# A change to a kernel

A Trainium2 kernel in Tile. Each change is traced through the code before it is run; then its result is given, and at the end why.

## The inputs

From the reference program:

~~~python
D_MODEL = 1024
BATCH = 1
SEQ = 512
DEPTH = 2
CTX_LEN = 256
GRID_W = 64
EPS = 1e-6
N_MOD = 6
N_HEADS = 8
N_KV_HEADS = 2
GQA_GROUP = N_HEADS // N_KV_HEADS
HEAD_DIM = 64
WINDOW = 128
ATTN_BLOCK = 128
ATTN_W = N_HEADS * HEAD_DIM
KV_W = N_KV_HEADS * HEAD_DIM
ROPE_BASE = 10000.0
ROPE_FREQS = HEAD_DIM // 4
POOL_SIZES = (2, 4, 8, 16)
POOL_GROUP_W = 64
POOL_W = len(POOL_SIZES) * POOL_GROUP_W
SGU_CHUNK = 128
SGU_GROUPS = 4
SGU_W = 256
SGU_GROUP_W = SGU_W // SGU_GROUPS
N_BRANCH = 3
Q_OFF = 0
K_OFF = Q_OFF + ATTN_W
V_OFF = K_OFF + KV_W
POOL_OFF = V_OFF + KV_W
SGU_U_OFF = POOL_OFF + POOL_W
SGU_V_OFF = SGU_U_OFF + SGU_W
GATE_OFF = SGU_V_OFF + SGU_W
IN_W = GATE_OFF + N_BRANCH * D_MODEL
PEER_HEADS = 8
PEER_KEYS = 128
PEER_EXPERTS = PEER_KEYS * PEER_KEYS
PEER_KEY_DIM = 256
PEER_HALF = PEER_KEY_DIM // 2
PEER_TOPK = 16
PEER_BLOCK = 128
kernel_name = "hybrid_dit_window_attn_pool_sgu_peer"
_drawn_inputs = setup_inputs
def setup_inputs(seed: int = 0) -> dict:
    key = jax.random.key(seed)
    ks = jax.random.split(key, 24)
    nrm = jax.random.normal
    f32 = jnp.float32
    L, D = DEPTH, D_MODEL
    return {
        "x": nrm(ks[0], (BATCH, SEQ, D), f32),
        "c": nrm(ks[1], (BATCH, D), f32),
        "ctx": nrm(ks[2], (BATCH, CTX_LEN, D), f32),
        "c_ctx": nrm(ks[3], (D,), f32),
        "w_mod": nrm(ks[4], (L, D, N_MOD * D), f32) * (0.5 * D ** -0.5),
        "b_mod": 0.02 * nrm(ks[5], (L, N_MOD * D), f32),
        "g_mix": 1.0 + 0.02 * nrm(ks[6], (L, D), f32),
        "g_ffn": 1.0 + 0.02 * nrm(ks[7], (L, D), f32),
        "w_in": nrm(ks[8], (L, D, IN_W), f32) * D ** -0.5,
        "attn_sink": 0.5 * nrm(ks[9], (L, N_HEADS), f32),
        "pool_w": nrm(ks[10], (L, len(POOL_SIZES), POOL_GROUP_W, POOL_GROUP_W), f32) * POOL_GROUP_W ** -0.5,
        "pool_scale": 1.0 + 0.02 * nrm(ks[11], (L, POOL_W), f32),
        "sgu_w": nrm(ks[12], (L, SGU_GROUPS, SGU_CHUNK, SGU_CHUNK), f32) * SGU_CHUNK ** -0.5,
        "sgu_b": 1.0 + 0.02 * nrm(ks[13], (L, SGU_GROUPS, SGU_CHUNK), f32),
        "w_br_attn": nrm(ks[14], (L, ATTN_W, D), f32) * ATTN_W ** -0.5,
        "w_br_pool": nrm(ks[15], (L, POOL_W, D), f32) * POOL_W ** -0.5,
        "w_br_sgu": nrm(ks[16], (L, SGU_W, D), f32) * SGU_W ** -0.5,
        "w_out": nrm(ks[17], (L, D, D), f32) * D ** -0.5,
        "peer_wq": nrm(ks[18], (L, D, PEER_HEADS * PEER_KEY_DIM), f32) * D ** -0.5,
        "peer_subkeys": nrm(ks[19], (L, PEER_HEADS, 2, PEER_KEYS, PEER_HALF), f32) * PEER_HALF ** -0.5,
        "peer_u": nrm(ks[20], (L, PEER_EXPERTS, D), f32) * D ** -0.5,
        "peer_v": 0.5 * nrm(ks[21], (L, PEER_EXPERTS, D), f32),
        "g_final": 1.0 + 0.02 * nrm(ks[22], (D,), f32),
    }
def setup_inputs(seed=0):
    import zlib
    import numpy as np
    out = dict(_drawn_inputs(seed))
    spreads = {}
    factors = {'g_mix': 4.432,
     'g_ffn': 25.352,
     'attn_sink': 8.0,
     'pool_scale': 5.971,
     'sgu_b': 19.228,
     'g_final': 8.028}
    for name, (base, spread) in spreads.items():
        noise = np.random.default_rng([zlib.crc32(name.encode()), seed]).standard_normal(out[name].shape)
        drawn = base * np.exp(spread * noise) if base else spread * noise
        out[name] = jnp.asarray(drawn.astype(out[name].dtype))
    for name, factor in factors.items():
        out[name] = (out[name] * factor).astype(out[name].dtype)
    return out
~~~

## The kernel

This version passes the check below. Parts that the changes do not touch are left out, as marked.

~~~python
from contextlib import ExitStack
import numpy as np
import concourse.bass as bass
import concourse.tile as tile
from concourse import mybir
from concourse._compat import with_exitstack
F32 = mybir.dt.float32
F32R = mybir.dt.float32r
F16 = mybir.dt.float16
I32 = mybir.dt.int32
U32 = mybir.dt.uint32
AF = mybir.ActivationFunctionType
ALU = mybir.AluOpType
AX = mybir.AxisListType
PSUM = bass.MemoryType.PSUM
DRAM = bass.MemoryType.DRAM
P = 128
D = 1024
NCH = D // P
SEQ = 512
CTX = 256
DEPTH = 2
EPS = 1e-6
NEG = -1e30
FLOW = -3.0e38
NM = 48
NEXP = P * P
SHUF = [(i + 16) % 32 for i in range(32)]
SLOTS = 128
NCAND = 136
GT = 32
GI = 4
GATHERED = (0, 96)
BRANCHES = ((1, "wbrP", 2), (2, "wbrS", 2), (0, "wbrA", 4))
RESIDENT = (28, 36)
RAW = (3, 5)
VRAW = ((5, 2), (5, 3))
class Background:
    def __init__(self):
        self.jobs = []
        self.busy = False
        self.in_order = False
    def add(self, gen, rate):
        job = [gen, rate, 0.0]
        self.jobs.append(job)
        return job
    def step(self, job):
        self.busy = True
        if next(job[0], self) is self:
            self.jobs.remove(job)
        self.busy = False
    def tick(self):
        if self.busy:
            return
        for job in list(self.jobs):
            job[2] += job[1]
            while job[2] >= 1.0 and job in self.jobs:
                job[2] -= 1.0
                self.step(job)
    def drain(self, job):
        while job in self.jobs:
            self.step(job)
@with_exitstack
def tile_backbone(ctx: ExitStack, tc: tile.TileContext, A, out, dbg=None):
    nc = tc.nc
    pe, dve, act, pool, sp = nc.tensor, nc.vector, nc.scalar, nc.gpsimd, nc.sync
    cp = ctx.enter_context(tc.tile_pool(name="const", bufs=1))
    dr = ctx.enter_context(tc.tile_pool(name="scratch", bufs=1, space=DRAM))
    bg = Background()
    A["vf"] = A["v"].rearrange("l i j d -> (l i j) d")
    def const(name, shape, dt, src):
        t = cp.tile(shape, dt, name=name)
        sp.dma_start(t, src)
        return t
    ident = const("ident", [P, P], F32, A["k_ident"])
    identR = cp.tile([P, P], F32R, name="identR")
    dve.tensor_copy(identR, ident)
    mask = cp.tile([P, 384], F32R, name="mask")
    with tc.tile_pool(name="tmp", bufs=1) as tmp:
        mask32 = tmp.tile([P, 384], F32, name="mask32")
        sp.dma_start(mask32, A["k_mask"])
        dve.tensor_copy(mask, mask32)
    io2 = cp.tile([P, P, 2], F16, name="io2")
    pool.iota(io2, pattern=[[1, P], [0, 2]], base=0, channel_multiplier=0, allow_small_or_imprecise_dtypes=True)
    io8 = cp.tile([P, 16, 8], F16, name="io8")
    pool.iota(io8, pattern=[[1, 16], [0, 8]], base=0, channel_multiplier=0, allow_small_or_imprecise_dtypes=True)
    ones = cp.tile([P, P], F32, name="ones")
    dve.memset(ones, 1.0)
    xT = cp.tile([P, NCH, SEQ], F32, name="xT")
    kcz = cp.tile([P, 2, 2, CTX], F32R, name="kcz")
    dve.memset(kcz.rearrange("p a b t -> p (a b t)").bitcast(F32), 0.0)
    vc = cp.tile([P, 2, P], F32, name="vc")
    gains = const("gains", [P, 5, NCH], F32, A["gains"])
    mod = [cp.tile([P, 2, NM], F32, name=f"mod{l}") for l in range(DEPTH)]
    bm = const("bm", [P, DEPTH, NM], F32, A["bmod"])
    cD = dr.tile([P, NCH, CTX], F32, name="cD")
    ctx_right = ExitStack()
    def load_silu(pl):
        silu = pl.tile([P, 2, D], F32, name="silu", tag="silu", bufs=1)
        sp.dma_start(silu, bass.AP(tensor=A["cond"].tensor, offset=A["cond"].offset, ap=[[0, P], [1, 2 * D]]))
        act.activation(silu, silu, AF.Silu)
        return silu
    def mod_load(pl, l, o, bufs):
        w = pl.tile([P, D], F32, name="wm", tag="wm", bufs=bufs)
        sp.dma_start(w, A["wmodT"][l, o])
        return w
    def mod_col(pl, silu, l, o, w, cd):
        j = pl.tile([P, D], F32, name="mj", tag="mj", bufs=1)
        dve.tensor_tensor_reduce(out=j, in0=w, in1=silu[:, cd], op0=ALU.mult, op1=ALU.add, scale=1.0,
                                 scalar=bm[:, l, o:o + 1], accum_out=mod[l][:, cd, o:o + 1])
    def mod_finish(l, cd, part):
        m = mod[l][:, cd]
        if part == 1:
            dve.scalar_tensor_tensor(m[:, 8:16], m[:, 8:16], 1.0, gains[:, l], op0=ALU.add, op1=ALU.mult)
        else:
            dve.tensor_scalar(m[:, 16:24], m[:, 16:24], 0.5, None, op0=ALU.mult)
            dve.scalar_tensor_tensor(m[:, 32:40], m[:, 32:40], 1.0, gains[:, 2 + l], op0=ALU.add, op1=ALU.mult)
    def mods_pe(pl, ps, l, conds):
        for g in range(16):
            o = 16 + 2 * g
            w = pl.tile([P, NCH, 256], F32, name="wmn", tag="wmn", bufs=1)
            sp.dma_start(w, A["wmodN"][g])
            p = ps.tile([P, 256], F32, name="pmod", tag="mm")
            for c in range(NCH):
                pe.matmul(p[:2], conds[:, c], w[:, c], start=c == 0, stop=c == NCH - 1)
            r = pl.tile([2, 256], F32, name="rmod", tag="rmod", bufs=2)
            act.copy(r, p[:2])
            yield
            t = ps.tile([P, 2, 2], F32, name="tmod", tag="po", bufs=1)
            for k in range(2):
                pe.transpose(t[:, k], r[:, k * P:(k + 1) * P], ident[:2, :2])
            dve.tensor_tensor(mod[l][:, :, o:o + 2], t.rearrange("p k c -> p c k"),
                              bm[:, l:l + 1, o:o + 2].to_broadcast([P, 2, 2]), op=ALU.add)
            yield
        for cd in range(2):
            mod_finish(l, cd, 2)
    def mods_dve(pl, silu):
        for o in range(8, 16):
            mod_col(pl, silu, 0, o, mod_load(pl, 0, o, 5), 0)
            yield
        mod_finish(0, 0, 1)
        for o in range(NM):
            conds = (1, 0) if o < 16 else (0,)
            w = mod_load(pl, 1, o, 5)
            for cd in conds:
                mod_col(pl, silu, 1, o, w, cd)
                yield
            if o in (15, 47):
                for cd in conds:
                    mod_finish(1, cd, 1 if o == 15 else 2)
    turn = [0.0, 0.5]
    rawp = [None, 0, 0]
    def raw_pool(es, bufs, parts=2):
        rawp[:] = [es.enter_context(tc.tile_pool(name="wr", bufs=1)), bufs, parts]
    def sub_engine():
        turn[0] += turn[1]
        if turn[0] >= 1.0:
            turn[0] -= 1.0
            return dve
        return pool
    def load_split(src, n, own):
        raw = rawp[0].tile([P, n], F32, name="wraw", tag="wraw", bufs=rawp[1])
        sp.dma_start(raw, src)
        hp_, bufs = (own, 1) if own else (rawp[0], rawp[2])
        hi = hp_.tile([P, n], F32R, name="whi", tag="whi", bufs=bufs)
        lo = hp_.tile([P, n], F32R, name="wlo", tag="wlo", bufs=bufs)
        act.copy(hi, raw)
        sub_engine().tensor_tensor(lo, raw, hi.bitcast(F32), op=ALU.subtract)
        return hi, lo
    class Weights:
        def __init__(self, srcs, ahead=1, own=None):
            self.srcs = list(srcs)
            self.own = own
            self.ready = [load_split(*self.srcs.pop(0), own) for _ in range(ahead)]
        def take(self):
            if self.srcs:
                self.ready.append(load_split(*self.srcs.pop(0), self.own))
            got = self.ready.pop(0)
            bg.tick()
            return got
    def split(hi, lo, src):
        act.copy(hi, src)
        dve.tensor_tensor(lo, src, hi.bitcast(F32), op=ALU.subtract)
    def mm3(ps, wh, wl, xh, xl):
        n = len(wh)
        for i in range(n):
            pe.matmul(ps, wh[i], xh[i], start=i == 0, stop=False)
            pe.matmul(ps, wh[i], xl[i], start=False, stop=False)
        for i in range(n):
            pe.matmul(ps, wl[i], xh[i], start=False, stop=i == n - 1)
    def chunks(t, n=NCH, w=P):
        return [t[:, i * w:(i + 1) * w] for i in range(n)]
    def rsqrt(v, wk, n):
        r = wk.tile([P, n], F32, name="nr", tag="nr", bufs=2)
        t = wk.tile([P, n], F32, name="nt", tag="nt", bufs=2)
        dve.tensor_scalar(t.bitcast(I32), v.bitcast(I32), 1, None, op0=ALU.arith_shift_right)
        dve.tensor_scalar(r.bitcast(I32), t.bitcast(I32), -1.0, float(0x5F3759DF), op0=ALU.mult, op1=ALU.add)
        for _ in range(4):
            dve.scalar_tensor_tensor(t, r, -0.5, r, op0=ALU.mult, op1=ALU.mult)
            dve.tensor_tensor(t, t, v, op=ALU.mult)
            dve.scalar_tensor_tensor(r, t, 1.5, r, op0=ALU.add, op1=ALU.mult)
        return r
    def rstd_bc(x, T, wk, ps, nt):
        nb = T // P
        gram = ps.tile([P, nb, P], F32, name="ngram", tag="mm")
        v = wk.tile([P, nb], F32, name="nv", tag="nv", bufs=1)
        for c in range(NCH):
            for b in range(nb):
                s = x[c][:, b * P:(b + 1) * P]
                pe.matmul(gram[:, b], s, s, start=c == 0 and b == 0, stop=c == NCH - 1 and b == nb - 1)
        for b in range(nb):
            j = wk.tile([P, P], F32, name="nj", tag="nj", bufs=1)
            dve.tensor_tensor_reduce(out=j, in0=gram[:, b], in1=ident, op0=ALU.mult, op1=ALU.add, scale=1.0 / D,
                                     scalar=EPS, accum_out=v[:, b:b + 1])
        r = rsqrt(v, wk, nb)
        dg = wk.tile([P, nb, P], F32, name="ndg", tag="at", bufs=nt)
        for b in range(nb):
            dve.tensor_scalar(dg[:, b], ident, r[:, b:b + 1], None, op0=ALU.mult)
        bc = ps.tile([P, T], F32, name="nbc", tag="mm")
        pe.matmul(bc, ones, dg.rearrange("p b t -> p (b t)"), start=True, stop=True)
        return bc
    def modulate(x, T, m, base, hp, wk, ps, nt, into=None):
        bc = rstd_bc(x, T, wk, ps, nt)
        h = None
        if into is None:
            h = hp.tile([P, 2, NCH, T], F32R, name="h", tag="h", bufs=1)
            into = parts(h)
        for c in range(NCH):
            t = wk.tile([P, T], F32, name="nx", tag="at", bufs=nt)
            dve.scalar_tensor_tensor(t, x[c], m[:, base + 8 + c:base + 9 + c], bc, op0=ALU.mult, op1=ALU.mult)
            sh = m[:, base + c:base + c + 1]
            act.activation(into[0][c], t, AF.Identity, bias=sh)
            dve.scalar_tensor_tensor(into[1][c], t, sh, into[0][c].bitcast(F32), op0=ALU.add, op1=ALU.subtract)
        return h
    def parts(h):
        return [h[:, 0, c] for c in range(NCH)], [h[:, 1, c] for c in range(NCH)]
    def proj(ps, ws, hh, hl, T):
        wh, wl = ws.take()
        p = ps.tile([P, T], F32, name="pj", tag="mm")
        mm3(p, chunks(wh), chunks(wl), hh, hl)
        return p
    def zero_padded(kz, src):
        for k in range(2):
            r = slice(64 * k, 64 * k + 64)
            split(kz[r, k, 0], kz[r, k, 1], src[r])
    def values(ps, l, hh, hl, nb, vN, gv):
        nv = P if gv is None else 384
        pt = []
        for _ in range(nb // 2):
            pc = ps.tile([P, 1024], F32, name="pvv", tag="pc", bufs=2)
            pt += [pc[:, :nv], pc[:, 512:512 + nv]]
        for c2 in range(NCH // 2):
            cc = slice(2 * c2, 2 * c2 + 2)
            raw = rawp[0].tile([P, 2, nv], F32, name="wvr", tag="wraw", bufs=rawp[1])
            sp.dma_start(raw, A["wvs"][l][:, cc, :nv])
            wh = rawp[0].tile([P, 2, nv], F32R, name="wvh", tag="whi", bufs=rawp[2])
            wl = rawp[0].tile([P, 2, nv], F32R, name="wvl", tag="wlo", bufs=rawp[2])
            split(wh, wl, raw)
            for k in range(2):
                c = 2 * c2 + k
                for b in range(nb):
                    s = slice(b * P, (b + 1) * P)
                    pe.matmul(pt[b], hh[c][:, s], wh[:, k], start=c == 0, stop=False)
                    pe.matmul(pt[b], hl[c][:, s], wh[:, k], start=False, stop=False)
                    pe.matmul(pt[b], hh[c][:, s], wl[:, k], start=False, stop=c == NCH - 1)
        for b in range(nb):
            act.copy(vN[:, b], pt[b][:, :P])
            if gv is not None:
                act.activation(gv[:, b], pt[b][:, P:], AF.Gelu_apprx_tanh)
    def ctx_keys_values(l, x, pl, ps, nt):
        into = [pl.tile([P, NCH, CTX], F32R, name="hc", tag=tg) for tg in ("yp", "yF")]
        hh, hl = [[t[:, c] for c in range(NCH)] for t in into]
        modulate(x, CTX, mod[l][:, 1], 0, None, pl, ps, nt, into=(hh, hl))
        kc = pl.tile([P, CTX], F32, name="kc", tag="rs", bufs=2)
        act.copy(kc, proj(ps, Weights([(A["winT"][l, 0], D)]), hh, hl, CTX))
        zero_padded(kcz, kc)
        values(ps, l, hh, hl, 2, vc, None)
    def mixer(l, x, lat, start=None, clear=None, before_attention=None, after_attention=None, finish=None):
        T = SEQ if lat else CTX
        nb = T // P
        m = mod[l][:, 0 if lat else 1]
        with ExitStack() as es:
            raw_pool(es, 3, 2 if lat else 3)
            pl = es.enter_context(tc.tile_pool(name="mx", bufs=1))
            ps = es.enter_context(tc.tile_pool(name="mps", bufs=3, space=PSUM))
            NAT = 4
            h = modulate([x[:, c] for c in range(NCH)], T, m, 0, pl, pl, ps, NAT)
            hh, hl = parts(h)
            if start is not None:
                start(pl, ps)
            def wbr(br, wn, nk):
                return [s_ for o in range(NCH) for s_ in ((A["winT"][l, 9 + br * NCH + o], D), (A[wn][l, o], nk * P))]
            ws = Weights([(A["winT"][l, o], D) for o in (7, 8, 5, 6)] + wbr(*BRANCHES[0]) + [(A["winT"][l, 0], D)]
                         + [s_ for g in range(4) for s_ in [(A["winT"][l, 1 + g], D)] + wbr(*BRANCHES[1])[4 * g:4 * g + 4]]
                         + wbr(*BRANCHES[2])
                         + [(A["wout"][l, o], D) for o in range(NCH)])
            vN = pl.tile([P, nb, P], F32, name="vN") if lat else vc
            uv = pl.tile([P, 2, 2 * T], F32, name="uv", tag="yF")
# ... lines 299 to 301 left out
            for i in range(2):
                act.activation(u[:, i], proj(ps, ws, hh, hl, T), AF.Gelu_apprx_tanh)
            vs = pl.tile([P, nb], F32, name="vs")
            for b in range(nb):
                j = pl.tile([P, 256], F32, name="vj", tag="rs", bufs=2)
# ... lines 307 to 312 left out
            sw = pl.tile([P, 4, P], F32, name="sw")
            sp.dma_start(sw, A["sguT"][l])
            sb = pl.tile([P, 2, P], F32, name="sb")
            for i in range(2):
                for k in range(2):
                    sp.dma_start(sb[64 * k:64 * k + 64, i], bass.AP(
                        tensor=A["sgub"].tensor, offset=A["sgub"].offset + (l * 4 + 2 * i + k) * P, ap=[[0, 64], [1, P]]))
            ys = pl.tile([P, 2, 2, T], F32R, name="ys", tag="ys")
            for i in range(2):
                p = ps.tile([P, nb, P], F32, name="pm", tag="mm")
                for b in range(nb):
                    for k in range(2):
                        g = 2 * i + k
                        pe.matmul(p[64 * k:64 * k + 64, b], gv[:, b, 64 * g:64 * g + 64], sw[:, g], start=True, stop=True)
                t = pl.tile([P, T], F32, name="yt", tag="tt", bufs=3)
                dve.tensor_tensor(t.rearrange("p (b q) -> p b q", b=nb), p, sb[:, i:i + 1].to_broadcast([P, nb, P]), op=ALU.add)
                dve.tensor_tensor(t, t, u[:, i], op=ALU.mult)
                split(ys[:, 0, i], ys[:, 1, i], t)
            pw = pl.tile([P, 2, P], F32, name="pw")
            dve.memset(pw, 0.0)
            for i in range(2):
                for k in range(2):
                    sp.dma_start(pw[64 * k:64 * k + 64, i, 64 * k:64 * k + 64], A["poolw"][l, 2 * i + k])
            psc = pl.tile([P, 2], F32, name="psc")
            sp.dma_start(psc, A["pscale"][l])
            yp = pl.tile([P, 2, 2, T], F32R, name="yp", tag="yp")
            W = T + 16
            for i in range(2):
                z = pl.tile([P, W], F32, name="z", tag="at", bufs=NAT)
                pool.memset(z[:, :8], 0.0)
                pool.memset(z[:, 8 + T:], 0.0)
                act.copy(z[:, 8:8 + T], proj(ps, ws, hh, hl, T))
                inv = pl.tile([P, T], F32, name="inv", tag="rs", bufs=2)
                sp.dma_start(inv, A["k_invl" if lat else "k_invc"][:, i])
                prev, s = z, 1
                for lev in range(2 * i + 2):
                    nxt = pl.tile([P, W], F32, name="zw", tag="at", bufs=NAT)
# ... lines 350 to 359 left out
                        pool.memset(nxt[part, W - q:W], 0.0)
                        pool.tensor_tensor(nxt[part, q:W - q], prev[part, 0:W - 2 * q], prev[part, 2 * q:W], op=ALU.add)
                    prev, s = nxt, 2 * s
                d = pl.tile([P, T], F32, name="pd", tag="tt", bufs=3)
                pool.tensor_tensor(d, prev[:, 8:8 + T], inv, op=ALU.mult)
                pool.tensor_tensor(d, d, z[:, 8:8 + T], op=ALU.subtract)
                p = ps.tile([P, T], F32, name="pp", tag="mm")
                pe.matmul(p, pw[:, i], d, start=True, stop=True)
                t = pl.tile([P, T], F32, name="pt", tag="tt", bufs=3)
                act.mul(t, p, psc[:, i:i + 1])
                split(yp[:, 0, i], yp[:, 1, i], t)
            mg = pl.tile([P, NCH, T], F32, name="mg", tag="mg", bufs=1)
            def branch(br, wn, nk):
                if br == 0:
                    yh = pl.tile([P, 4, T], F32R, name="yh", tag="yp")
                    yl = pl.tile([P, 4, T], F32R, name="yl", tag="ys")
                    for k in range(4):
                        split(yh[:, k], yl[:, k], yF[:, k])
                    y = [yh[:, k] for k in range(4)], [yl[:, k] for k in range(4)]
                else:
                    yy = yp if br == 1 else ys
                    y = [yy[:, 0, k] for k in range(2)], [yy[:, 1, k] for k in range(2)]
                for o in range(NCH):
                    pg = proj(ps, ws, hh, hl, T)
                    th = pl.tile([P, T], F32, name="th", tag="tt", bufs=3)
                    act.activation(th, pg, AF.Tanh, scale=0.5)
                    wh, wl = ws.take()
                    pb = ps.tile([P, T], F32, name="pb", tag="mm")
                    mm3(pb, chunks(wh, nk), chunks(wl, nk), *y)
                    if br == 1:
                        dve.scalar_tensor_tensor(mg[:, o], th, 1.0, pb, op0=ALU.add, op1=ALU.mult)
                    else:
                        t = pl.tile([P, T], F32, name="mt", tag="tt", bufs=3)
                        dve.scalar_tensor_tensor(t, th, 1.0, pb, op0=ALU.add, op1=ALU.mult)
                        pool.tensor_tensor(mg[:, o], mg[:, o], t, op=ALU.add)
                    yield
            def whole(steps):
                for _ in steps:
                    pass
            whole(branch(*BRANCHES[0]))
            second = branch(*BRANCHES[1])
            if clear is not None:
                clear()
            at = es.enter_context(tc.tile_pool(name="att", bufs=1))
            if lat:
                cos = at.tile([P, T], F32, name="cos")
                sp.dma_start(cos, A["k_cos"])
                sin = at.tile([P, T], F32, name="sin")
                sp.dma_start(sin, A["k_sin"])
            def rope(t):
                s = pl.tile([P, T], F32, name="rs", tag="rs", bufs=2)
                dve.stream_shuffle(s, t, SHUF)
                pool.tensor_tensor(s, s, sin, op=ALU.mult)
                dve.tensor_tensor(t, t, cos, op=ALU.mult)
                dve.tensor_tensor(t, t, s, op=ALU.add)
            kT = at.tile([P, T], F32, name="kT", tag="qT", bufs=2)
            act.copy(kT, proj(ps, ws, hh, hl, T))
            if lat:
                rope(kT)
                kz = at.tile([P, 2, 2, T], F32R, name="kz")
                dve.memset(kz.rearrange("p a b t -> p (a b t)").bitcast(F32), 0.0)
                zero_padded(kz, kT)
            else:
                zero_padded(kcz, kT)
            if before_attention is not None:
                before_attention(pl, at, ps, NAT)
            sk = at.tile([P, 8], F32, name="sk")
            sp.dma_start(sk, bass.AP(tensor=A["sink"].tensor, offset=A["sink"].offset + l * 8, ap=[[0, P], [1, 8]]))
            nsk = at.tile([P, 8], F32, name="nsk")
            dve.tensor_scalar(nsk, sk, -1.0, None, op0=ALU.mult)
            yF = pl.tile([P, 4, T], F32, name="yF", tag="yF")
            for g in range(4):
                q = at.tile([P, T], F32, name="qT", tag="qT", bufs=2)
                act.mul(q, proj(ps, ws, hh, hl, T), 0.125)
                if lat:
                    rope(q)
                qs2 = at.tile([P, 2, T], F32R, name="qs2", tag="qs2", bufs=2)
                split(qs2[:, 0], qs2[:, 1], q)
                po = ps.tile([P, T], F32, name="po", tag="po", bufs=1)
                for b in range(nb):
                    if (g * nb + b) % (nb // 2) == 0:
                        next(second)
                    qs = slice(b * P, (b + 1) * P)
                    b0, b1 = (max(b - 1, 0), min(b + 2, nb)) if lat else (0, 0)
                    nw = (b1 - b0) * P
                    mo = (b0 - b + 1) * P
                    segs = [(vN, j, (j - b0) * P) for j in range(b0, b1)] + [(vc, j, nw + j * P) for j in range(2)]
                    pr = []
                    for kv in range(2):
                        hd = 4 * kv + g
                        s = pl.tile([P, nw + CTX], F32, name="s", tag="at", bufs=NAT)
                        st = at.tile([P, 4], F32, name="st", tag="st", bufs=6)
                        pc = ps.tile([P, 1024], F32, name="pc", tag="pc", bufs=2)
                        def scores(o, kz_, last):
                            pe.matmul(o, qs2[:, 0, qs], kz_[:, 0], start=True, stop=False)
                            pe.matmul(o, qs2[:, 0, qs], kz_[:, 1], start=False, stop=False)
                            pe.matmul(o, qs2[:, 1, qs], kz_[:, 0], start=False, stop=last)
                        if lat:
                            pw_ = pc[:, 512 - nw:512]
                            scores(pw_, kz[:, kv, :, b0 * P:b1 * P], False)
                            pe.matmul(pw_, identR, mask[:, mo:mo + nw], start=False, stop=True)
                        scores(pc[:, 512:512 + CTX], kcz[:, kv], True)
                        sc = pc[:, 512 - nw:512 + CTX]
                        dve.tensor_reduce(st[:, 0:1], sc, axis=AX.X, op=ALU.max, negate=True)
                        dve.tensor_tensor(st[:, 0:1], st[:, 0:1], nsk[:, hd:hd + 1], op=ALU.min)
                        act.activation(s, sc, AF.Exp, bias=st[:, 0:1], accum_out=st[:, 1:2])
                        act.activation(st[:, 2:3], sk[:, hd:hd + 1], AF.Exp, bias=st[:, 0:1])
                        dve.tensor_tensor(st[:, 1:2], st[:, 1:2], st[:, 2:3], op=ALU.add)
                        dve.reciprocal(st[:, 1:2], st[:, 1:2])
                        dg = at.tile([P, P], F32, name="dg", tag="dg", bufs=4)
                        dve.tensor_scalar(dg, ident, st[:, 1:2], None, op0=ALU.mult)
                        pr.append((s, dg))
                    for n0 in range(0, len(segs), 2):
                        sg = segs[n0:n0 + 2]
                        pt = ps.tile([P, 2, 2, P], F32, name="ptp", tag="mm")
# ... lines 475 to 478 left out
                        sT = pl.tile([P, 2, 2, P], F32, name="sT", tag="rs", bufs=2)
# ... lines 480 to 489 left out
            mr = pl.tile([P, 2, NCH, T], F32R, name="mr", tag="h")
# ... lines 491 to 493 left out
            for o in range(NCH):
                wh, wl = ws.take()
                p = ps.tile([P, T], F32, name="pw_", tag="mm")
# ... lines 497 to 500 left out
    def retrieval(pk, ps, l, h, T, R, sc, nsc, own=None):
        nb = T // P
        hh, hl = parts(h)
        R += [dict(sf=pk.tile([P, 2, 16, 8], F16, name=f"sf{b}"), ts=pk.tile([P, 16, 8], F32, name=f"ts{b}"),
                  tp=pk.tile([P, 16, 8], U32, name=f"tp{b}"), si=pk.tile([P, 2, 16, 8], U32, name=f"si{b}")) for b in range(nb)]
        ws = Weights([(A["wq"][l, n], D) for n in range(16)], 0, own)
        for hd in range(8):
            sbk = pk.tile([P, 2, P], F32, name="sbk", tag="sbk", bufs=2)
            sp.dma_start(sbk, A["subk"][l][:, 2 * hd:2 * hd + 2])
            sv = [pk.tile([P, 2, 16], F32, name="sv", tag=f"sv{b}", bufs=2) for b in range(nb)]
            for p_ in range(2):
                wh, wl = ws.take()
                pq = ps.tile([P, T], F32, name="pq", tag="mm")
                mm3(pq, chunks(wh), chunks(wl), hh, hl)
                q = pk.tile([P, T], F32, name="q", tag="q", bufs=2)
                act.copy(q, pq)
                s = ps.tile([P, nb, P], F32, name="sc", tag=sc, bufs=nsc)
                for b in range(nb):
                    pe.matmul(s[:, b], q[:, b * P:(b + 1) * P], sbk[:, p_], start=True, stop=True)
                for b in range(nb):
                    s2 = pk.tile([P, P], F32, name="s2", tag="s2", bufs=2)
                    si = R[b]["si"][:, p_, :, hd]
                    v = sv[b][:, p_]
                    dve.max(v[:, 0:8], s[:, b])
                    dve.max_index(si[:, 0:8], v[:, 0:8], s[:, b])
                    dve.match_replace(s2, in_to_replace=v[:, 0:8], in_values=s[:, b], imm_value=FLOW)
                    dve.max(v[:, 8:16], s2)
                    dve.max_index(si[:, 8:16], v[:, 8:16], s2)
                if p_ == 0:
                    yield
            for b in range(nb):
                cand = pk.tile([P, NCAND], F32, name="cand", tag="cand", bufs=2)
                v1, v2 = sv[b][:, 0], sv[b][:, 1]
                dve.tensor_tensor(cand[:, :P].rearrange("p (a b) -> p a b", a=8),
                                  v1[:, 0:8].unsqueeze(2).to_broadcast([P, 8, 16]),
                                  v2[:, None, :].to_broadcast([P, 8, 16]), op=ALU.add)
                dve.tensor_scalar(cand[:, P:], v1[:, 8:16], v2[:, 0:1], None, op0=ALU.add)
                c2 = pk.tile([P, NCAND], F32, name="c2", tag="c2", bufs=2)
                ts, tp = R[b]["ts"][:, :, hd], R[b]["tp"][:, :, hd]
                dve.max(ts[:, 0:8], cand)
                dve.max_index(tp[:, 0:8], ts[:, 0:8], cand)
                dve.match_replace(c2, in_to_replace=ts[:, 0:8], in_values=cand, imm_value=FLOW)
                dve.max(ts[:, 8:16], c2)
                dve.max_index(tp[:, 8:16], ts[:, 8:16], c2)
            yield
    def experts(pk, r, nk=16):
        def sm(name, dt=F32, bufs=1):
            return pk.tile([P, SLOTS], dt, name=name, tag=name, bufs=bufs)
# ... lines 549 to 561 left out
        for n, (pos, nm) in enumerate(((a_, "ri"), (b_, "rj"))):
            t = sm(nm)
            for k0 in range(0, 16, nk):
                ks = slice(k0, k0 + nk)
                oh = pk.tile([P, nk, 16, 8], F16, name="loh", tag="loh", bufs=1)
# ... lines 567 to 577 left out
        z = pk.tile([P, 8], F32, name="zz", tag="zz", bufs=2)
# ... lines 579 to 582 left out
    gp = ctx.enter_context(tc.tile_pool(name="gat", bufs=1))
    g4 = [None]
    NG4 = 4
    def gather_prepare(pk, ps, l, r, h, t0, n, slot, nk=16):
        ri, rj, e = experts(pk, r, nk)
        b = dict(n=n, t0=t0, hN=gp.tile([P, D], F32, name="hN", tag=f"hN{slot}"),
                 idx=gp.tile([P, SLOTS], I32, name="idx", tag=f"idx{slot}"),
                 gate=gp.tile([P, SLOTS], F32, name="gate", tag=f"gate{slot}"), dots=gp.tile([P, SLOTS], F32, name="dots", tag="dots"))
        f = pk.tile([P, SLOTS], F32, name="f", tag="hf", bufs=1)
# ... lines 592 to 594 left out
        for half in range(2):
            pt = ps.tile([P, 4, P], F32, name="ph", tag="mm")
# ... lines 597 to 602 left out
    def gather(blocks):
        def rows(table, b, s):
            g = g4[0].tile([P, D], F32, name="g4", tag="g4", bufs=NG4)[:b["n"]]
            pool.indirect_dma_start(out=g, out_offset=None, in_=A[table],
                                    in_offset=bass.IndirectOffsetOnAxis(ap=b["idx"][:b["n"], s:s + 1], axis=0))
            return g
        lag = NG4 - 2
        for b in blocks:
            hN, dots, gate = (b[k][:b["n"]] for k in ("hN", "dots", "gate"))
            for table in ("u", "vf"):
                got = [rows(table, b, s) for s in range(lag)]
                for s in range(SLOTS):
                    if s + lag < SLOTS:
                        got.append(rows(table, b, s + lag))
                    g = got.pop(0)
                    w = gate[:, s:s + 1]
                    if table == "u":
                        ins = dve.tensor_tensor_reduce(out=g, in0=g, in1=hN, op0=ALU.mult, op1=ALU.add, scale=1.0, scalar=0.0,
                                                 accum_out=dots[:, s:s + 1])
                    elif s == 0:
                        ins = dve.tensor_scalar(hN, g, w, None, op0=ALU.mult)
                    else:
                        ins = dve.scalar_tensor_tensor(hN, g, w, hN, op0=ALU.mult, op1=ALU.add)
                    if bg.in_order:
                        tc.keep_in_program_order(ins)
                    yield
                if table == "u":
                    act.activation(dots, dots, AF.Gelu_apprx_tanh)
                    dve.tensor_tensor(gate, dots, gate, op=ALU.mult)
    def gather_add(ps, tag, x, b, m):
        n, t0 = b["n"], b["t0"]
        for half in range(2):
            pt = ps.tile([P, 4, P], F32, name="ga", tag=tag)
            for k in range(4):
                pe.transpose(pt[:, k, :n], b["hN"][:n, (4 * half + k) * P:(4 * half + k + 1) * P], ident[:n, :n])
            for k in range(4):
                c = 4 * half + k
                xs = x[c][:, t0:t0 + n]
                dve.scalar_tensor_tensor(xs, pt[:, k, :n], m[:, 40 + c:41 + c], xs, op0=ALU.mult, op1=ALU.add)
    def peer(l, rates):
        n_g = GATHERED[l]
        T = SEQ - n_g
        x, m = xT, mod[l][:, 0]
        gd = dr.tile([T // GT, P // GI, P, GI, GT], F32, name=f"gd{l}")
        ad = dr.tile([P, P, T], F32, name=f"ad{l}")
# ... lines 648 to 650 left out
        def pace(r):
            for job in bg.jobs:
                job[1] = r
        pace(rates[0])
        kept = {}
        with ExitStack() as es:
            pl = es.enter_context(tc.tile_pool(name="px", bufs=1))
            ps = es.enter_context(tc.tile_pool(name="pps", bufs=3, space=PSUM))
            with tc.tile_pool(name="pn", bufs=1) as pn:
                h = modulate([x[:, c] for c in range(NCH)], SEQ, m, 24, pl, pn, ps, 4)
            hh, hl = ([a[:, n_g:] for a in hs] for hs in parts(h))
            cols = pl.tile([P, 4, SEQ], F16, name="cols")
            def activations(ws, a):
                wh, wl = ws.take()
                pa = ps.tile([P, T], F32, name="pa", tag="mm")
                mm3(pa, chunks(wh), chunks(wl), hh, hl)
                act.activation(a, pa, AF.Gelu_apprx_tanh)
            with tc.tile_pool(name="pk", bufs=1) as pk, tc.tile_pool(name="pu", bufs=1) as pu, ExitStack() as er:
                raw_pool(er, RAW[0], 3)
                ws = Weights([(A["uT"][l, i], D) for i in range(spilled)])
                def gates(b, res):
                    pt = ps.tile([P, 3, P], F32, name="ptr", tag="sc", bufs=3)
# ... lines 673 to 676 left out
                    gf = pk.tile([P, P], F32, name="gf", tag="lf", bufs=1)
# ... lines 678 to 681 left out
                    for t0 in range(max(b * P, n_g), (b + 1) * P, 8):
                        td = t0 - n_g
                        if td % GT == 0:
                            gs = pu.tile([P, P, GT], F32, name="gs", tag="gs", bufs=2)
                        def oh(nm):
                            return pu.tile([P, 4, P, 2], F16, name=nm, tag=nm, bufs=2)
                        def col(n):
                            return cols[:, n, t0:t0 + 8].rearrange("p (a b) -> p a b", b=2)[:, :, None, :].to_broadcast([P, 4, P, 2])
# ... lines 690 to 695 left out
                        for q in range(2):
                            pg = ps.tile([P, 4, P], F32, name="pg", tag="pg", bufs=2)
# ... lines 698 to 706 left out
                def front():
                    R = []
# ... lines 709 to 721 left out
                for i in range(spilled):
                    a = pu.tile([P, T], F32, name="a", tag="a", bufs=2)
                    activations(ws, a)
                    act.dma_start(ad[i], a)
                    if i == 40:
                        pace_ = [j for j in bg.jobs if j is not fj]
                        for j in pace_:
                            j[1] = rates[1]
                bg.drain(fj)
            ar = ctx_right.enter_context(tc.tile_pool(name=f"ar{l}", bufs=1, side="right"))
            with ExitStack() as er:
# ... lines 733 to 735 left out
                for i in range(spilled, P):
                    kept[i] = ar.tile([P, T], F32, name=f"a{i}")
                    activations(ws, kept[i])
        with tc.tile_pool(name="vx", bufs=2) as vx, tc.tile_pool(name="vps", bufs=1, space=PSUM) as ps, ExitStack() as er:
            raw_pool(er, *VRAW[l])
            pace(rates[3])
            acc = [ps.tile([P, T], F32, name=f"acc{c}") for c in range(NCH)]
# ... lines 743 to 745 left out
            def weighted(n):
                i = order[n]
                if n % GI == 0:
                    g[0] = vx.tile([P, T // GT, GI, GT], F32, name="g", tag="g")
                    sp.dma_start(g[0], gd[:, i // GI].rearrange("t p i s -> p t i s"))
                if i in kept:
                    a = kept[i]
                else:
                    a = vx.tile([P, T], F32, name="a2", tag="a2", bufs=3)
                    sp.dma_start(a, ad[i])
                w = vx.tile([P, T], F32, name="w", tag="w")
                dve.tensor_tensor(w.rearrange("p (t s) -> p t s", s=GT), a.rearrange("p (t s) -> p t s", s=GT),
                                  g[0][:, :, i % GI], op=ALU.mult)
                ah = vx.tile([P, T], F32R, name="ah", tag="ah", bufs=3)
                al = vx.tile([P, T], F32R, name="al", tag="al", bufs=3)
                split(ah, al, w)
                return ah, al
            ready = weighted(0)
            for n in range(P):
# ... lines 765 to 768 left out
                for c in range(NCH):
                    s = slice(c * P, (c + 1) * P)
                    pe.matmul(acc[c], wh[:, s], ah, start=n == 0, stop=False)
                    pe.matmul(acc[c], wh[:, s], al, start=False, stop=False)
                    pe.matmul(acc[c], wl[:, s], ah, start=False, stop=n == P - 1)
            for c in range(NCH):
                dve.scalar_tensor_tensor(x[:, c, n_g:], acc[c], m[:, 40 + c:41 + c], x[:, c, n_g:], op0=ALU.mult, op1=ALU.add)
            for job in own:
                bg.drain(job)
        ctx_right.close()
        if blocks:
            with tc.tile_pool(name="aps", bufs=2, space=PSUM) as ps:
                for b in blocks:
                    gather_add(ps, "mm", [x[:, c] for c in range(NCH)], b, m)
    cblocks = []
    right = ExitStack()
    hp = right.enter_context(tc.tile_pool(name="hc", bufs=1, side="right"))
    cx = ExitStack()
    cxp = cx.enter_context(tc.tile_pool(name="cx", bufs=1, side="right"))
    cT = cxp.tile([P, NCH, CTX], F32, name="cT")
    sp.dma_start(cT, A["ctxT"])
    with tc.tile_pool(name="m0", bufs=1) as m0:
        silu = load_silu(m0)
        for o in range(16):
            w = mod_load(m0, 0, o, 5)
# ... lines 794 to 796 left out
        mod_finish(0, 1, 1)
        sp.dma_start(xT, A["xT"])
        turn[1] = 0.2
        conds = m0.tile([P, NCH, 2], F32, name="conds")
        sp.dma_start(conds, A["condT"])
        act.activation(conds, conds, AF.Silu)
        mj = []
        def rest_of_mods(pl, ps):
            mj.append(bg.add(mods_pe(m0, ps, 0, conds), 0.7))
            mj.append(bg.add(mods_dve(m0, silu), 1.25))
        hc = []
        def context_norm(pl, ps, nt):
            for job in mj:
                bg.drain(job)
            sp.dma_start(cD, cT)
            hc.append(modulate([cT[:, c] for c in range(NCH)], CTX, mod[0][:, 1], 24, hp, pl, ps, nt))
        mixer(0, cT, False, start=rest_of_mods, finish=context_norm)
    cx.close()
    def context_experts(pk, ps):
        R = []
        yield from retrieval(pk, ps, 0, hc[0], CTX, R, "po", 1, pk)
        for b in range(2):
            cblocks.append(gather_prepare(pk, ps, 0, R[b], hc[0], b * P, P, b, 8)[1])
            yield
    jobs = []
    def find_experts(pl, ps):
        pk = right.enter_context(tc.tile_pool(name="pkc", bufs=1, side="right"))
        jobs.append(bg.add(context_experts(pk, ps), 1.5))
    def gather_experts():
        bg.drain(jobs.pop())
        right.close()
        g4[0] = ctx.enter_context(tc.tile_pool(name="g4", bufs=1, side="right"))
        jobs.append(bg.add(gather(cblocks), 0.8))
    def dump(k):
        if dbg is not None:
            sp.dma_start(dbg[f"x{k}"], xT)
    turn[1] = 0.4
    def faster():
        jobs[0][1] = 4.0
    mixer(0, xT, True, start=find_experts, clear=gather_experts, after_attention=faster)
    dump(1)
    with tc.manual_schedule(engines={mybir.EngineType.Pool}):
        peer(0, (2.0, 1.4, 1.4, 1.25))
    dump(2)
    def second_context(pl, at, ps, nt):
        bg.drain(jobs.pop())
        half = [at.tile([P, 4, CTX], F32, name=f"cT{k}", tag="qs2", bufs=2) for k in range(2)]
        for k in range(2):
            sp.dma_start(half[k], cD[:, 4 * k:4 * k + 4])
        xs = [half[c // 4][:, c % 4] for c in range(NCH)]
        for b in range(2):
            gather_add(ps, "mm", xs, cblocks[b], mod[0][:, 1])
        ctx_keys_values(1, xs, pl, ps, nt)
    jobs[0][1] = 3.5
    bg.in_order = True
    mixer(1, xT, True, before_attention=second_context)
    dump(3)
    with tc.manual_schedule(engines={mybir.EngineType.Pool}):
        peer(1, (0, 1.0, 1.1, 1.1))
    dump(4)
    with tc.tile_pool(name="fin", bufs=1) as pf, tc.tile_pool(name="fps", bufs=2, space=PSUM) as ps:
        bc = rstd_bc([xT[:, c] for c in range(NCH)], SEQ, pf, ps, 4)
        for c in range(NCH):
            o = pf.tile([P, SEQ], F32, name="o", tag="o", bufs=3)
            dve.scalar_tensor_tensor(o, xT[:, c], gains[:, 4, c:c + 1], bc, op0=ALU.mult, op1=ALU.mult)
            sp.dma_start(out[:, c], o)
def _layout(inputs):
    def a(n):
        return np.asarray(inputs[n])
    def cols(v):
        return v.reshape(-1, P).T
    def tiles(w):
        k, o = w.shape
        return w.reshape(k // P, P, o // P, P).transpose(2, 1, 0, 3).reshape(o // P, P, k)
    L = DEPTH
# ... lines 872 to 875 left out
    r = {
        "xT": a("x")[0].T.reshape(NCH, P, SEQ).transpose(1, 0, 2),
        "ctxT": a("ctx")[0].T.reshape(NCH, P, CTX).transpose(1, 0, 2),
        "cond": np.concatenate([a("c")[0], a("c_ctx")]),
        "condT": np.stack([a("c")[0], a("c_ctx")]).reshape(2, NCH, P).transpose(2, 1, 0),
# ... lines 881 to 890 left out
        "sgub": a("sgu_b"),
        "wbrA": np.stack([tiles(w[qperm]) for w in a("w_br_attn")]),
        "wbrP": np.stack([tiles(w) for w in a("w_br_pool")]),
        "wbrS": np.stack([tiles(w) for w in a("w_br_sgu")]),
        "wout": np.stack([tiles(w) for w in a("w_out")]),
        "wq": np.stack([tiles(w) for w in a("peer_wq")]),
# ... lines 897 to 902 left out
    t = np.arange(SEQ)
    inv = f(10000.0) ** (-np.arange(16, dtype=f) / f(16))
    ang = np.stack([(t // 64).astype(f)[:, None] * inv, (t % 64).astype(f)[:, None] * inv], 1)
    cos, sin = np.cos(ang).astype(f), np.sin(ang).astype(f)
    r["k_cos"] = np.tile(np.stack([cos, cos], 2).reshape(SEQ, 64).T, (2, 1))
    r["k_sin"] = np.tile(np.stack([-sin, sin], 2).reshape(SEQ, 64).T, (2, 1))
    qi, kj = np.arange(P)[:, None], np.arange(384)[None, :]
    r["k_mask"] = np.where(np.abs(kj - 128 - qi) <= 128, 0.0, NEG).astype(f)
    r["k_ident"] = np.eye(P, dtype=f)
    for n, T in (("k_invl", SEQ), ("k_invc", CTX)):
        t = np.arange(T)
        rows = [1.0 / (np.clip(t + s // 2, 0, T) - np.clip(t - s // 2, 0, T)) for s in (2, 4, 8, 16)]
        r[n] = np.repeat(np.stack(rows), 64, 0).reshape(2, P, T).transpose(1, 0, 2).astype(f)
    return {k: np.ascontiguousarray(v) for k, v in r.items()}
def kernel(**inputs):
    import concourse.bacc as _bacc
    from concourse.bass_utils import run_bass_kernel_spmd as _run
    arrays = {f"in_{k}_dram": v for k, v in _layout(inputs).items()}
    nc = _bacc.Bacc("TRN2", target_bir_lowering=False, num_devices=1)
    aps = {k[3:-5]: nc.dram_tensor(k, v.shape, mybir.dt.from_np(v.dtype), kind="ExternalInput").ap() for k, v in arrays.items()}
    out = nc.dram_tensor("out_0_dram", (P, NCH, SEQ), F32, kind="ExternalOutput").ap()
    with tile.TileContext(nc) as tc:
        tile_backbone(tc, aps, out)
    r = _run(nc, [arrays], core_ids=[0])
    o = np.asarray(r.results[0]["out_0_dram"])
    return np.ascontiguousarray(o.transpose(1, 0, 2).reshape(D, SEQ).T)[None]
~~~

## The check

Each version is built for the chip and then run in the instruction-level simulator with its race detector on. The run must end, and the outputs must be finite and agree with the reference within bounds. A version can fail by a data race, a semaphore race, a deadlock, NaN or inf, wrong values, a read of memory that it has not written, or a refusal by the build. The simulator fills memory that was never written with NaN and refuses most reads of bytes that still belong to an earlier tile. Tile gives a tile its slot at its first write; tiles of one tag take their slots in the order in which the code first writes them, while other ready work may be reordered; a deadlock over slots is found when the kernel is built. The race detector takes semaphore waits and drains, with what follows from them, as order. Queue order serves between TensorE's matmuls and transposes, except in the row-tile case below; on another engine it does not order a compute instruction's write after an earlier compute instruction's read, whatever the distance. It also counts as data races, when nothing orders them, two engines on one PSUM bank and 32-partition quadrant, reads included; two matmuls from different row tiles of one tiling mode into one bank and quadrant; and two Pool instructions in which different Q7 cores both read or both write the same 16 partitions, the cores being counted from each operand's start partition. A wait on an engine's compute instruction covers its earlier compute instructions. Most reads of SBUF or PSUM bytes last written under another tensor's name are refused, padding included.

## Change 1, to the kernel above

~~~diff
--- before.py
+++ after.py
@@ -31,7 +31,7 @@
 GT = 32
 GI = 4
 GATHERED = (0, 96)
-BRANCHES = ((1, "wbrP", 2), (2, "wbrS", 2), (0, "wbrA", 4))
+BRANCHES = ((2, "wbrS", 2), (1, "wbrP", 2), (0, "wbrA", 4))
 RESIDENT = (28, 36)
 RAW = (3, 5)
 VRAW = ((5, 2), (5, 3))
@@ -337,12 +337,13 @@
             sp.dma_start(psc, A["pscale"][l])
             yp = pl.tile([P, 2, 2, T], F32R, name="yp", tag="yp")
             W = T + 16
+            means = []
             for i in range(2):
                 z = pl.tile([P, W], F32, name="z", tag="at", bufs=NAT)
                 pool.memset(z[:, :8], 0.0)
                 pool.memset(z[:, 8 + T:], 0.0)
                 act.copy(z[:, 8:8 + T], proj(ps, ws, hh, hl, T))
-                inv = pl.tile([P, T], F32, name="inv", tag="rs", bufs=2)
+                inv = pl.tile([P, T], F32, name="inv", tag="tt", bufs=3)
                 sp.dma_start(inv, A["k_invl" if lat else "k_invc"][:, i])
                 prev, s = z, 1
                 for lev in range(2 * i + 2):
@@ -360,14 +361,10 @@
                         pool.memset(nxt[part, W - q:W], 0.0)
                         pool.tensor_tensor(nxt[part, q:W - q], prev[part, 0:W - 2 * q], prev[part, 2 * q:W], op=ALU.add)
                     prev, s = nxt, 2 * s
-                d = pl.tile([P, T], F32, name="pd", tag="tt", bufs=3)
+                d = pl.tile([P, T], F32, name="pd", tag="rs", bufs=2)
+                means.append(d)
                 pool.tensor_tensor(d, prev[:, 8:8 + T], inv, op=ALU.mult)
                 pool.tensor_tensor(d, d, z[:, 8:8 + T], op=ALU.subtract)
-                p = ps.tile([P, T], F32, name="pp", tag="mm")
-                pe.matmul(p, pw[:, i], d, start=True, stop=True)
-                t = pl.tile([P, T], F32, name="pt", tag="tt", bufs=3)
-                act.mul(t, p, psc[:, i:i + 1])
-                split(yp[:, 0, i], yp[:, 1, i], t)
             mg = pl.tile([P, NCH, T], F32, name="mg", tag="mg", bufs=1)
             def branch(br, wn, nk):
                 if br == 0:
@@ -386,7 +383,7 @@
                     wh, wl = ws.take()
                     pb = ps.tile([P, T], F32, name="pb", tag="mm")
                     mm3(pb, chunks(wh, nk), chunks(wl, nk), *y)
-                    if br == 1:
+                    if br == 2:
                         dve.scalar_tensor_tensor(mg[:, o], th, 1.0, pb, op0=ALU.add, op1=ALU.mult)
                     else:
                         t = pl.tile([P, T], F32, name="mt", tag="tt", bufs=3)
@@ -397,6 +394,12 @@
                 for _ in steps:
                     pass
             whole(branch(*BRANCHES[0]))
+            for i in range(2):
+                p = ps.tile([P, T], F32, name="pp", tag="mm")
+                pe.matmul(p, pw[:, i], means[i], start=True, stop=True)
+                t = pl.tile([P, T], F32, name="pt", tag="tt", bufs=3)
+                act.mul(t, p, psc[:, i:i + 1])
+                split(yp[:, 0, i], yp[:, 1, i], t)
             second = branch(*BRANCHES[1])
             if clear is not None:
                 clear()
@@ -852,7 +855,7 @@
     mixer(1, xT, True, before_attention=second_context)
     dump(3)
     with tc.manual_schedule(engines={mybir.EngineType.Pool}):
-        peer(1, (0, 1.0, 1.1, 1.1))
+        peer(1, (0, 1.0, 1.2, 1.2))
     dump(4)
     with tc.tile_pool(name="fin", bufs=1) as pf, tc.tile_pool(name="fps", bufs=2, space=PSUM) as ps:
         bc = rstd_bc([xT[:, c] for c in range(NCH)], SEQ, pf, ps, 4)
~~~

### Trace

**1. The diff, hunk by hunk.**
- `BRANCHES`: the branch with `br` 2 (`wbrS`) comes first, `br` 1 (`wbrP`) second, `br` 0 last. It touches the list in `ws`, `whole(branch(*BRANCHES[0]))` and `second`.
- `means = []`; `inv` goes from tag `rs` (2 slots) to `tt` (3 slots).
- `d` goes from `tt` to `rs` and is kept in `means`. The pool matmul, `act.mul` and the split into `yp` leave the loop.
- `if br == 1` becomes `if br == 2` for the write that starts `mg`.
- The removed block returns after the first branch, reading `means[i]` and writing `yp`.
- `peer(1, ...)`: two rates go from 1.1 to 1.2.

**2. Weight order.** Does each `take()` still get its own matrix? The list opens with o = 7, 8, 5, 6: two for `u`, two for the pool's `z`. Next come 16 entries from `wbr(*BRANCHES[0])`, alternating `winT[l, 9+16+o]` and `wbrS[l, o]`. `branch(2, ...)` takes them in that order: `proj`, then `ws.take()`. Then `winT[l, 0]` feeds `kT`. Each g has one q weight and four entries of `BRANCHES[1]`, which is two steps. `next(second)` runs when `(g * nb + b) % (nb // 2) == 0`: for nb = 4 at b = 0 and 2, for nb = 2 at b = 0 and 1, so two steps per g and eight in all. `wbrS` and `wbrP` both have nk = 2, so widths agree as well. The order is right.

**3. Who starts `mg`?** The first branch now has br = 2 and takes `dve.scalar_tensor_tensor(mg[:, o], ...)` for o = 0..7. Branches 1 and 0 then do `mg[:, o] + t` on Pool, all operands in SBUF. The write comes first, so no unwritten read arises here.

**4. Tag `rs`, two slots.** Can the two held `d` tiles starve another `rs` tile? `vj` comes before them and is used within its own iteration. With i = 0, `d` takes one slot, and with i = 1 the other. Both last until the two matmuls after `whole(branch(*BRANCHES[0]))`. The first branch allocates `th` and `mt` from `tt`, PSUM from `mm`, and weights from `wraw`, `whi`, `wlo`: nothing from `rs`. Next in `rs` are `kc` or `rope`'s `s`, after the moved block. Background jobs draw on `m0`, `pkc`, `gat` and `g4`, not on `pl`'s `rs`. Those slots come free without depending on a later `rs` tile.

**5. Tag `tt`, three slots.** The order is `yt`, `yt`, `inv`, `inv`, then `th`/`mt` pairs, then `pt`, `pt`. `inv` is freed by the Pool multiply, `yt` by its split. `z` in `at` still ends with the subtract into `d`, and the last `zw` with the multiply into `d`. The tiles of `tt` and `d` are [P, T] fp32 tiles whose slot size is unchanged, and the operands moved (`means[i]` as an fp32 moving operand in SBUF) are legal as before. No trouble here.

**6. When is `yp` written and read now?** `yp` is `pl.tile([P, 2, 2, T], F32R, name="yp", tag="yp")`, and `pl` has `bufs=1`, so the tag has one slot. Its first write is now `split(yp[:, 0, i], yp[:, 1, i], t)` after the first branch. Its readers are the matmuls of `branch(1, ...)`, which is `second`: `mm3(pb, ..., *y)`, issued only through `next(second)` inside the attention loop. Generator creation runs none of its body, and `y` is formed at the first `next`, after the split. The values read would be sound in the two mixers of layer 0.

**7. Does anything else want tag `yp` in that interval?** The interval runs from the moved split to the eighth `next(second)`. `yh` with tag `yp` belongs to `branch(0, ...)`, whose weights come after those eight steps. But `ctx_keys_values` has `into = [pl.tile([P, NCH, CTX], F32R, name="hc", tag=tg) for tg in ("yp", "yF")]`. It gets mixer 1's own `pl`, through `before_attention(pl, at, ps, NAT)` and `second_context`. That call stands after `kT` and before `for g in range(4)`, squarely inside the interval. Sizes match: `yp` is 2·2·512·4 = 8192 bytes per partition and `hc` is 8·256·4 = 8192, so both live in the one slot.

Before the change, `second` was the br = 2 branch and read `ys`; `yp`'s readers finished in the first branch. Now `yp` still has eight steps of readers to come when `hc` needs the slot.

**8. Could the scheduler run `second` before `hc`?** Follow the waits in mixer 1.
- `modulate(..., into=(hh, hl))` writes `into[0][c]`, the first write of `hc` in `yp`. It waits for `yp`'s release, hence for all matmuls of `second`, up to o = 7.
- Those need weights in tags `whi`/`wlo`, two slots for the lat mixer (`raw_pool(es, 3, 2)`). `ws` is only one load ahead.
- In code order, `Weights([(A["winT"][l, 0], D)])` in `ctx_keys_values` and four `wvh`/`wvl` pairs of `values` come between and use the same `whi`/`wlo` tags.
- The context key weight leaves its slot only after `mm3` with `hh`, `hl`, that is with `hc`. Each `wvh` waits for matmuls that read `hc` as well.

Tiles of a tag are first written in code order, so the later weights of `second` cannot pass the context's five tiles in two slots. The ring is: `hc` waits for `yp`'s readers, they wait for weight slots, and the slots wait for `hc`'s readers. The attention's scores also read `kcz`, which `ctx_keys_values` fills. No other ready work breaks this ring.

**9. Remaining places.** The `yF` half of `hc` follows `uv`, whose readers ended with `ys`, so it is not an added wait. The rates 1.2 change only how often jobs of the second `peer` step; the parts of `peer` left out do not alter the order of mixer 1. Lines 299–312 and 475–500 are left out, but none can move `yp`'s readers ahead of `before_attention`.

**10. Weighing.** The tag exchange, weight order and `mg` start hold. The single `yp` slot in layer 1 does not: the requests form a cycle on every schedule, without any racing access, since the slot is simply never handed over. The forecast is a deadlock over slots, found when the kernel is built.

Verdict before the run: it deadlocks (chance of passing: 4 in 100).

### Result

The version deadlocked.

~~~text
DeadlockException: Deadlock detected!
Tile wvh_23839 (needed by I-23841, InstTensorCopy from kernel.py::182) is waiting for a slot of tag 'whi' of pool 'wr' (bufs=2); all of that tag's slots are held by whi_23641, whi_23802.
Tile wvr_23891 (needed by I-23892, InstDMACopy from kernel.py::255) is waiting for a slot of tag 'wraw' of pool 'wr' (bufs=3); all of that tag's slots are held by wvr_23837, wvr_23855, wvr_23873.
Tile hc_23722 (needed by I-23769, InstActivation from kernel.py::232) is waiting for a slot of tag 'yp' of pool 'mx' (bufs=1); all of that tag's slots are held by yp_23000.
Tile nx_23783 (needed by I-23784, InstTensorScalarPtr from kernel.py::230) is waiting for a slot of tag 'at' of pool 'mx' (bufs=4); all of that tag's slots are held by nx_23767, nx_23771, nx_23775, nx_23779.
If the tiles on a line above must be live at the same time, raise bufs= for their tag or give some of them another tag.
  line 927, in kernel: with tile.TileContext(nc) as tc:
~~~

## Trying a fix

Steps 7 and 8 found this: `hc_23722` waits for `yp_23000`, while `wvh_23839` finds both `whi` slots held. Layer 1 must give `hc` a slot that `second` does not read; `ys` is now idle there and has the same size, so the deferred projection can stay.

~~~diff
--- before.py
+++ after.py
@@ -269,5 +269,5 @@
                 act.activation(gv[:, b], pt[b][:, P:], AF.Gelu_apprx_tanh)
     def ctx_keys_values(l, x, pl, ps, nt):
-        into = [pl.tile([P, NCH, CTX], F32R, name="hc", tag=tg) for tg in ("yp", "yF")]
+        into = [pl.tile([P, NCH, CTX], F32R, name="hc", tag=tg) for tg in ("ys", "yF")]
         hh, hl = [[t[:, c] for c in range(NCH)] for t in into]
         modulate(x, CTX, mod[l][:, 1], 0, None, pl, ps, nt, into=(hh, hl))
~~~

The last readers of `ys` are now the first branch's matmuls, traced before `second_context`, so `hc` waits for nothing later. `yl` takes `ys` only in `branch(0, ...)`, after the context matmuls. Both tiles are 8192 bytes per partition, so the space total stays. The remaining risk is a second fault behind this one, in the two held `rs` tiles or the changed rates; the sum in `mg` only swaps its first two addends. Chance of passing: 93 in 100.

The patched version passed the check.

The pass confirms that moving the first `hc` to `ys` ends the deadlock, with the pool projection still deferred; the patched version was not run on a chip. The patch cures the fault. It adds no excess order: `hc` now follows readers of `ys` that the code issues before `second_context`. It gives up no part of the change. No run tested the tag moves or the rates alone.

## Why change 1 failed

The rule, stated with the check, is that tiles of one tag are first written in the order in which the code writes them. With one slot, a later tile of the tag therefore waits for every reader of the earlier one. Before the change `second` read `ys`, and the readers of `yp` had ended with the first branch, ahead of `ctx_keys_values`.

On a chip. The build stops while the instructions are being ordered, so no program exists and nothing reaches a chip.

The trace in hindsight. The forecast was right. Step 7 decided it, by putting the `hc` request between the split into `yp` and the eighth `next(second)`; step 8 closed the ring through `whi`.

Steps 4 and 5 each hold a slip. Step 4 says "The first branch allocates `th` and `mt` from `tt`" and step 5 "then `th`/`mt` pairs, then `pt`, `pt`". With `br == 2` first, that branch takes the direct write to `mg` and allocates eight `th` and no `mt` before the `pt` tiles. Step 4 also says that next in `rs` are `kc` or `rope`'s `s`. In the latent mixers `rope(kT)` comes before any `kc`, and in the context mixer, which has neither, the next is `sT`; all still come after the moved block. Its list of what background jobs draw on leaves out `wr`, from which `context_experts` takes `wraw`, and PSUM. None of these conclusions changes, and the patched version passed with the `rs` and `tt` exchange in place.

Step 9 on `uv` leans partly on left-out lines. Its ranges of left-out lines are too wide, since lines 302 to 306, 479, 490 and 494 to 496 are printed, and it omits 350 to 359.

To carry over. When a reordering makes a tile live longer, count against its tag's slots every other request for the tag, in callbacks too, that falls before its last reader. Where the slots run out, check whether that reader, or a slot that its operands or its output need, waits in turn for the new request.
